# A change to a kernel

A Trainium2 kernel in Tile. Each change is traced through the code before it is run; then its result is given, and at the end why.

## The inputs

From the reference program:

~~~python
D_MODEL = 1024
BATCH = 1
SEQ = 1024
DEPTH = 1
GRID_W = 64
CTX_LEN = 256
HEAD_DIM = 64
NA_HEADS = 8
NA_WIDTH = NA_HEADS * HEAD_DIM
NA_WIN_H = 8
NA_WIN_W = 16
HY_WIDTH = D_MODEL // 2
HY_ORDER = 2
HY_SHORT = 3
HY_EMB = 33
HY_BANDS = (HY_EMB - 1) // 2
HY_FFN = 64
HY_FAST_DECAY = 0.3
HY_SLOW_DECAY = 1.5
HY_TARGET = 1e-2
HY_FILTER_SCALE = 0.008
HY_PROJ = (HY_ORDER + 1) * HY_WIDTH
FFN_HIDDEN = -(-(8 * D_MODEL) // (3 * 256)) * 256
N_MOD = 6
ROPE_THETA = 10000.0
RMS_EPS = 1e-6
NEG_INF = -1e30
IN_SPLITS = (NA_WIDTH, 2 * NA_WIDTH, 3 * NA_WIDTH, 3 * NA_WIDTH + HY_WIDTH,
             3 * NA_WIDTH + 2 * HY_WIDTH, 3 * NA_WIDTH + HY_PROJ, 3 * NA_WIDTH + HY_PROJ + D_MODEL)
IN_WIDTH = 3 * NA_WIDTH + HY_PROJ + 2 * D_MODEL
kernel_name = 'hybrid_na_hyena_dit_block'
_drawn_inputs = setup_inputs
def setup_inputs(seed: int = 0) -> dict:
    key = jax.random.key(seed)
    ks = jax.random.split(key, 32)
    f32 = jnp.float32
    def nrm(k, shape, scale):
        return jax.random.normal(k, shape, f32) * scale
    return {
        'x': nrm(ks[0], (BATCH, SEQ, D_MODEL), 1.0),
        'c': nrm(ks[1], (BATCH, D_MODEL), 1.0),
        'ctx': nrm(ks[2], (BATCH, CTX_LEN, D_MODEL), 1.0),
        'c_ctx': nrm(ks[3], (D_MODEL,), 1.0),
        'w_ada': nrm(ks[4], (DEPTH, D_MODEL, N_MOD * D_MODEL), D_MODEL ** -0.5),
        'b_ada': nrm(ks[5], (DEPTH, N_MOD * D_MODEL), 0.02),
        'norm1_g': 1.0 + nrm(ks[6], (DEPTH, D_MODEL), 0.02),
        'norm2_g': 1.0 + nrm(ks[7], (DEPTH, D_MODEL), 0.02),
        'w_in': nrm(ks[8], (DEPTH, D_MODEL, IN_WIDTH), D_MODEL ** -0.5),
        'na_rpb': nrm(ks[9], (DEPTH, NA_HEADS, 2 * NA_WIN_H - 1, 2 * NA_WIN_W - 1), 0.1),
        'hy_conv_w': nrm(ks[10], (DEPTH, HY_SHORT, HY_PROJ), HY_SHORT ** -0.5),
        'hy_conv_b': nrm(ks[11], (DEPTH, HY_PROJ), 0.02),
        'hy_ffn_w1': nrm(ks[12], (DEPTH, HY_EMB, HY_FFN), HY_EMB ** -0.5),
        'hy_ffn_b1': nrm(ks[13], (DEPTH, HY_FFN), 0.1),
        'hy_ffn_w2': nrm(ks[14], (DEPTH, HY_FFN, HY_FFN), HY_FFN ** -0.5),
        'hy_ffn_b2': nrm(ks[15], (DEPTH, HY_FFN), 0.1),
        'hy_sin_freq': 1.0 + nrm(ks[16], (DEPTH, HY_FFN), 0.05),
        'hy_ffn_w3': nrm(ks[17], (DEPTH, HY_FFN, 2 * HY_ORDER * HY_WIDTH), HY_FILTER_SCALE),
        'hy_bias': nrm(ks[18], (DEPTH, HY_ORDER, HY_WIDTH), 0.2),
        'w_na_o': nrm(ks[19], (DEPTH, NA_WIDTH, D_MODEL), NA_WIDTH ** -0.5),
        'w_hy_o': nrm(ks[20], (DEPTH, HY_WIDTH, D_MODEL), HY_WIDTH ** -0.5),
        'w_out': nrm(ks[21], (DEPTH, D_MODEL, D_MODEL), D_MODEL ** -0.5),
        'ffn_w1': nrm(ks[22], (DEPTH, D_MODEL, FFN_HIDDEN), D_MODEL ** -0.5),
        'ffn_w3': nrm(ks[23], (DEPTH, D_MODEL, FFN_HIDDEN), D_MODEL ** -0.5),
        'ffn_w2': nrm(ks[24], (DEPTH, FFN_HIDDEN, D_MODEL), FFN_HIDDEN ** -0.5),
        'final_g': 1.0 + nrm(ks[25], (D_MODEL,), 0.02),
    }
def setup_inputs(seed=0):
    import zlib
    import numpy as np
    out = dict(_drawn_inputs(seed))
    spreads = {}
    factors = {'norm1_g': 3.081, 'norm2_g': 6.051, 'na_rpb': 8.0, 'final_g': 2.835}
    for name, (base, spread) in spreads.items():
        noise = np.random.default_rng([zlib.crc32(name.encode()), seed]).standard_normal(out[name].shape)
        drawn = base * np.exp(spread * noise) if base else spread * noise
        out[name] = __import__('jax').numpy.asarray(drawn.astype(out[name].dtype))
    for name, factor in factors.items():
        out[name] = (out[name] * factor).astype(out[name].dtype)
    return out
~~~

## The kernel

This version passes the check below. Parts that the changes do not touch are left out, as marked.

~~~python
import math
from contextlib import ExitStack
import numpy as np
import concourse.bass as bass
import concourse.tile as tile
from concourse import mybir
from concourse.masks import make_identity
F32 = mybir.dt.float32
F32R = mybir.dt.float32r
AF = mybir.ActivationFunctionType
ALU = mybir.AluOpType
AX = mybir.AxisListType
PSUM = bass.MemoryType.PSUM
DRAM = bass.MemoryType.DRAM
P = 128
D = 1024
T = 1024
TC = 256
# ... lines 19 to 36 left out
def _constants():
# ... lines 38 to 43 left out
    for ci, ks in enumerate(CLASSES):
        for j, kk in enumerate(ks):
            th = TWO_PI * np.mod(n1 * (16 * k1 + kk + 0.5), 2048.0) / 2048.0
# ... lines 47 to 50 left out
            inv[ci, :, j, 0], inv[ci, :, j, 1], inv[ci, :, j, 2] = c.T, -s.T, s.T
    out["dft_f"], out["dft_i"] = fwd, inv
    L = T
# ... lines 54 to 59 left out
    out["feat"] = np.ascontiguousarray(np.concatenate([z.T, z[rev].T], 0))
    lo, hi = math.log(1e-2) / 1.5, math.log(1e-2) / 0.3
    deltas = np.abs(np.linspace(lo, hi, 512, dtype=f32))
    tr = t[rev].copy()
    tr[0] = 1000.0
    out["rates"] = np.ascontiguousarray(deltas.reshape(2, 1, 256))
    out["times"] = np.ascontiguousarray(-np.stack([t, tr], -1).reshape(8, P, 2).transpose(1, 0, 2))
    tok = np.arange(T)
    rows, cols = (tok // 64).astype(f32), (tok % 64).astype(f32)
    invf = (f32(10000.0) ** (-np.arange(16, dtype=f32) / f32(16))).astype(f32)
    cs, sn = np.zeros((P, T), f32), np.zeros((P, T), f32)
    for p in range(P):
        d = p % 64
        ang = ((rows if d < 32 else cols) * invf[d % 16]).astype(f32).astype(np.float64)
        cs[p] = np.cos(ang)
        sn[p] = np.sin(ang) * (-1.0 if d % 32 < 16 else 1.0)
    out["rope"] = np.stack([cs, sn])
    return out
def _layout(i):
    A = lambda n: np.asarray(i[n])
    C = np.ascontiguousarray
    out = {}
    out["x"] = C(A("x")[0])
# ... lines 83 to 88 stand in the diff
    out["w_in"] = C(A("w_in")[0].reshape(8, P, 40, P).transpose(2, 1, 0, 3)).reshape(40, P, D)
    rp = np.zeros((8, RPB_LEN), np.float32)
    rp[:, RPB_FRONT:RPB_FRONT + 480].reshape(8, 15, 32)[:, :, :31] = A("na_rpb")[0]
    win = np.full((8, 2, 4, P, 12, 32), NEG, np.float32)
    for rb in range(2):
        for cb in range(4):
            for q in range(P):
                r, c = q // 16, q % 16
                k0 = min(max(8 * rb + r - 4, 0), 8) - 4 * rb
                c0 = min(max(16 * cb + c - 8, 0), 48) - CBASE[cb]
                at = RPB_FRONT - 32 * r - c + 32 * (7, 3)[rb] + COFF[cb]
                grid = rp[:, at:at + 384].reshape(8, 12, 32)
                win[:, rb, cb, q, k0:k0 + 8, c0:c0 + 16] = grid[:, k0:k0 + 8, c0:c0 + 16]
    out["rpb"] = win.reshape(8, 2, 4, P, 384)
    out["cw"] = C(np.concatenate([A("hy_conv_w")[0], A("hy_conv_b")[0][None]], 0).reshape(4, 12, P).transpose(2, 1, 0))
    mlp = np.zeros((P, 2 * P + 3), np.float32)
    for j in range(2):
        r = slice(64 * j, 64 * j + 64)
        mlp[33 * j:33 * j + 33, r] = A("hy_ffn_w1")[0]
        mlp[r, P + 64 * j:P + 64 * j + 64] = A("hy_ffn_w2")[0]
        for n, k in enumerate(("hy_ffn_b1", "hy_ffn_b2", "hy_sin_freq")):
            mlp[r, 2 * P + n] = A(k)[0]
    out["mlp"] = mlp
    out["fw3"] = C(A("hy_ffn_w3")[0].reshape(64, 2, D).transpose(1, 0, 2)).reshape(P, D)
    out["hbias"] = C(A("hy_bias")[0].reshape(1, 2, 2, 256))
    for n, s in (("w_na_o", "wna"), ("w_hy_o", "why")):
        out[s] = C(A(n)[0].reshape(4, P, 8, P).transpose(2, 1, 0, 3)).reshape(8, P, 512)
    out["wout"] = C(A("w_out")[0].reshape(8, P, D))
    for n, s in (("ffn_w1", "w1"), ("ffn_w3", "w3")):
        out[s] = C(A(n)[0].reshape(8, P, NH, P).transpose(2, 1, 0, 3)).reshape(NH, P, D)
    out["w2"] = C(A("ffn_w2")[0].reshape(NH, P, D))
    out["fg"] = C(A("final_g")[None])
    return out
def _merged(*gens):
    live = [[g, n, 0] for g, n in gens]
    while live:
        live.sort(key=lambda e: (e[2] + 0.5) / e[1])
        e = live[0]
        try:
            n = next(e[0])
        except StopIteration:
            live.remove(e)
            continue
        n = 1 if n is None else n
        e[2] += n
        yield n
def _merge(*gens):
    for _ in _merged(*gens):
        pass
class Block:
    def __init__(self, tc, a, out, dump=None):
# ... lines 140 to 148 stand in the diff
    def split(self, hi, lo, src):
        self.nc.scalar.copy(hi, src)
        self.nc.vector.tensor_sub(lo, src, hi.bitcast(F32))
    def weights(self, pool, src, n=D, tag="w"):
        nc = self.nc
        raw = pool.tile([P, D], F32, tag=tag + "r", name=tag + "r")[:, :n]
        nc.sync.dma_start(raw, src)
        hi = pool.tile([P, D], F32R, tag=tag + "h", name=tag + "h")[:, :n]
        lo = pool.tile([P, D], F32R, tag=tag + "l", name=tag + "l")[:, :n]
        self.split(hi, lo, raw)
        return hi, lo
    def gemm(self, ps, w, x, nk, width=512, pos=0, pin=False):
        nc = self.nc
        (wh, wl), (xh, xl) = w, x
        n = 3 * nk
        i = 0
        for k in range(nk):
            for ww, xx in ((wl, xh), (wh, xl), (wh, xh)):
                mm = nc.tensor.matmul(ps, ww[:, k * P:(k + 1) * P], xx[:, k, pos:pos + width],
                                      start=(i == 0), stop=(i == n - 1))
                if pin:
                    self.tc.keep_in_program_order(mm)
                i += 1
    def setup(self, pool):
        nc, a = self.nc, self.a
        self.ident = pool.tile([P, P], F32, name="ident")
        make_identity(nc, self.ident)
        self.eps = pool.tile([P, 1], F32, name="eps")
# ... lines 177 to 206 stand in the diff
        nc.scalar.activation(std, ssq, AF.Sqrt, bias=self.eps, scale=1.0 / D)
        r = pool.tile([P, n], F32, tag=tag, name=tag)
        nc.vector.reciprocal(r, std)
        return r
    def turned(self, psf, xs, k):
        pt = psf.tile([P, 512], F32, tag="f", name="hT_ps")
        for j, x in enumerate(xs):
# ... lines 214 to 236 stand in the diff
            xs.append(x)
        def normed(j0, n, tag):
            for j in range(j0, j0 + n):
                junk = pool.tile([P, D], F32, tag="junk", name="junk", bufs=1)
                sq = nc.scalar.activation(junk, xs[j], AF.Square, accum_out=ssq[:, j:j + 1])
                if j0:
                    self.tc.keep_in_program_order(sq)
            r = self.rstd(pool, ssq[:, j0:j0 + n], n, tag)
            for j in range(n):
                x = xs[j0 + j]
                if j % 2 and not j0:
                    nc.scalar.activation(x, x, AF.Copy, scale=r[:, j:j + 1])
                else:
                    nc.vector.tensor_scalar_mul(x, x, r[:, j:j + 1])
        mlp = self.filter_hidden(mp, hid, psf)
# ... lines 252 to 279 stand in the diff
        self.modulated(pool, psf, xs[8:], 2, self.mod1[:, 1], hcT[0], hcT[1])
        yield
    def filter_hidden(self, pool, hid, psf):
        nc, a = self.nc, self.a
        m = pool.tile([P, 2 * P + 3], F32, name="mlp")
        nc.scalar.dma_start(m, a["mlp"])
        z = pool.tile([P, T], F32, name="feat")
        nc.scalar.dma_start(z[0:66], a["feat"])
        w1, w2, col = m[0:66, 0:P], m[:, P:2 * P], m[:, 2 * P:]
        for w, src, b, dst in ((w1, z[0:66], 0, z), (w2, z, 1, hid)):
            arg = pool.tile([P, T], F32, tag="farg", name="farg", bufs=1)
            kf = pool.tile([P, T], F32, tag="fkf", name="fkf", bufs=1)
            for h in range(2):
                sl = slice(h * 512, (h + 1) * 512)
                ps = psf.tile([P, 512], F32, tag="f", name="mlp_ps")
                self.tc.keep_in_program_order(nc.tensor.matmul(ps, w, src[:, sl], start=True, stop=True))
                nc.vector.tensor_scalar(arg[:, sl], ps, col[:, b:b + 1], col[:, 2:3], op0=ALU.add, op1=ALU.mult)
            nc.vector.tensor_scalar(kf, arg, 1.0 / TWO_PI, MAGIC, op0=ALU.mult, op1=ALU.add)
            nc.vector.tensor_scalar(kf, kf, MAGIC, None, op0=ALU.subtract)
            nc.vector.scalar_tensor_tensor(arg, kf, -C1, arg, op0=ALU.mult, op1=ALU.add)
            nc.vector.scalar_tensor_tensor(arg, kf, -C2, arg, op0=ALU.mult, op1=ALU.add)
# ... lines 301 to 303 left out
    def filters(self, pool, psf, hid, w3):
        nc, a = self.nc, self.a
        for hf in range(2):
            rates = pool.tile([P, 256], F32, tag="rates", name="rates", bufs=1)
            nc.sync.dma_start(rates, a["rates"][hf].broadcast_to((P, 256)))
            for o in range(2):
                v = [pool.tile([P, 4, 2, 256], F32, tag="v8", name="fv") for _ in range(2)]
                c0 = o * 512 + hf * 256
                for n2 in range(0, 8, 2):
                    dec, ps = [], []
                    for j in range(2):
                        dec.append(pool.tile([P, 512], F32, tag="dec", name="dec", bufs=2))
                        for n in range(2):
                            nc.scalar.activation(dec[j][:, n * 256:(n + 1) * 256], rates, AF.Exp,
                                                 scale=self.times[:, n2 + n, j:j + 1])
                        ps.append(psf.tile([P, 512], F32, tag="f", name="filt_ps"))
                    for n in range(2):
                        for j in range(2):
                            mm = nc.tensor.matmul(ps[j][:, n * 256:(n + 1) * 256],
                                                  hid[64 * j:64 * j + 64, (n2 + n) * P:(n2 + n + 1) * P],
                                                  w3[64 * j:64 * j + 64, c0:c0 + 256], start=True, stop=True)
# ... lines 325 to 334 left out
                nc.vector.scalar_tensor_tensor(v[0][0:1, 0, 0, :], b, 2.0 ** -10, v[0][0:1, 0, 0, :],
                                               op0=ALU.mult, op1=ALU.add)
# ... lines 337 to 392 left out
        ps = psf.tile([P, 512], F32, tag="f", name="dft_ps")
# ... lines 394 to 397 left out
    def conv(self, pool, psf, psc, o, hf):
# ... lines 399 to 432 left out
        def combine(ci, pb, bp):
# ... lines 434 to 443 left out
            if ci % 2:
# ... lines 445 to 451 left out
                nc.vector.scalar_tensor_tensor(w[:, 1], eb[:, 1], cb, ea[:, 1], op0=ALU.mult, op1=ALU.add)
                nc.vector.scalar_tensor_tensor(d[:, 1], eb[:, 1], -cb, ea[:, 1], op0=ALU.mult, op1=ALU.add)
                be = math.pi * (2 * kap + 1) / 8
                t = math.tan(be)
                nc.vector.scalar_tensor_tensor(w[:, 2:4, 0, :], d[:, :, 1, :], -t, d[:, :, 0, :], op0=ALU.mult, op1=ALU.add)
                nc.vector.scalar_tensor_tensor(w[:, 2:4, 1, :], d[:, :, 0, :], t, d[:, :, 1, :], op0=ALU.mult, op1=ALU.add)
# ... lines 458 to 460 left out
        for st in range(7):
            n = 0
            if 1 <= st < 5:
                us[st - 1] = list(spectra())
            if 2 <= st < 6:
                pbs[st - 2] = inverse(ys.pop(st - 2))
            if st >= 3:
                combine(st - 3, *pbs.pop(st - 3))
                n += 2 if st % 2 else 7
            if st < 4:
                parts()
                n += 1.9 if st % 2 else 5.4
            if 1 <= st < 5:
                ys[st - 1] = product(st - 1, us.pop(st - 1))
# ... lines 475 to 482 left out
        nc.vector.scalar_tensor_tensor(y[:, 2:4], w2[:, 2:4, 0, :], c2, w0[:, 2:4, 0, :], op0=ALU.mult, op1=ALU.add)
        nc.vector.tensor_sub(fl(w0[:, 0:2]), fl(w0[:, 0:2]), fl(w2[:, 0:2]))
        nc.vector.scalar_tensor_tensor(fl(w0[:, 2:4]), fl(w2[:, 2:4]), -c2, fl(w0[:, 2:4]), op0=ALU.mult, op1=ALU.add)
# ... lines 486 to 493 left out
        for c in range(2):
            st = self.stg.tile([P, T], F32, tag="o", name="yhT")
            for h in range(2):
                ps = psf.tile([P, 512], F32, tag="f", name="yh_ps")
                for n in range(4):
                    nc.tensor.transpose(ps[:, n * P:(n + 1) * P], y[:, 4 * h + n, c * P:(c + 1) * P], self.ident)
                nc.scalar.copy(st[:, h * 512:(h + 1) * 512], ps)
            nc.gpsimd.dma_start(self.yhd[2 * hf + c], st)
        yield 0.1
    def tokens(self, psc, src, n, dst):
        nc = self.nc
        for h in range((n + 3) // 4):
            m = min(4, n - 4 * h)
            ps = psc.tile([P, 512], F32, tag="c", name="tm_ps")
            for j in range(m):
                nc.tensor.transpose(ps[:, j * P:(j + 1) * P], src[:, (4 * h + j) * P:(4 * h + j + 1) * P], self.ident)
# ... lines 510 to 526 stand in the diff
            elif f < 12:
                nc.scalar.copy(st[:, sl], pt)
            elif f < 24:
                c0, c1, c2, cb = (self.cw[:, f - 12, n:n + 1] for n in range(4))
                nc.scalar.activation(st[:, sl], pt, AF.Identity, bias=cb, scale=c1)
                def tap(d0, d1, src, c):
                    nc.vector.scalar_tensor_tensor(st[:, d0:d1], src, c, st[:, d0:d1], op0=ALU.mult, op1=ALU.add)
                with self.tc.high_priority():
                    if h == 0:
                        edge = self.stg.tile([P, 1], F32, tag="edge", name="edge")
                        nc.vector.tensor_copy(edge, ps[0][:, 511:512])
                        ps.append(edge)
                        tap(1, 512, ps[0][:, 0:511], c0)
                        tap(0, 511, ps[0][:, 1:512], c2)
                    else:
                        tap(512, 513, ps[1], c0)
                        tap(513, T, ps[2][:, 0:511], c0)
                        tap(511, T - 1, ps[2], c2)
            else:
                nc.scalar.activation(st[:, sl], pt, AF.Copy if f < 32 else AF.Sigmoid)
        def finish(f, w, st):
            if 4 <= f < 12:
                pc = psc.tile([P, 512], F32, tag="c", name="ctx_ps")
                self.gemm(pc[:, 0:TC], w, hcT, 8, TC)
            for t in turn:
                self.tokens(psc, *t)
            turn.clear()
            if f < 8:
                nc.gpsimd.dma_start(self.qkd[f], st)
            elif f < 12:
                turn.append((st, 8, self.vd.rearrange("(n p) c -> p n c", p=P)[:, :, (f - 8) * P:(f - 7) * P]))
            elif f < 24:
                g, cc = (f - 12) // 4, f % 4
                turn.append((st, 8, (self.zd[0] if g == 0 else self.hxd[g - 1])[cc // 2][:, :, (cc % 2) * P:(cc % 2 + 1) * P]))
            else:
                nc.gpsimd.dma_start(self.gd[f - 24], st)
            if 4 <= f < 12:
                sc = self.stc.tile([P, TC], F32, tag="oc", name="projc")
                nc.scalar.copy(sc, pc[:, 0:TC])
                if f < 8:
# ... lines 567 to 573 stand in the diff
                    with self.tc.high_priority():
                        self.ready[f] = self.weights(wpool, self.a["w_in"][f])
            ws = [self.ready.pop(f) for f in group]
            sts = [self.stg.tile([P, T], F32, tag="o", name="proj") for _ in group]
            pss = [[] for _ in group]
            for h in range(2):
                for f, w, st, ps in zip(group, ws, sts, pss):
                    half(f, w, st, ps, h)
                    if self.fine:
                        if h:
# ... lines 584 to 591 stand in the diff
                for f, w, st in zip(group, ws, sts):
                    self.left -= 1
                    finish(f, w, st)
                    yield
    def attention(self, pool, kpool, prep, psums):
        nc, a = self.nc, self.a
        pin = self.tc.keep_in_program_order
        rope = [kpool.tile([P, T], F32, name=f"rope{j}") for j in range(2)]
        for j in range(2):
            nc.sync.dma_start(rope[j], a["rope"][j])
        vg = self.vd.rearrange("(r c) f -> r c f", c=64)
        nbias = 4
        bias = [kpool.tile([P, 640], F32, name=f"bias{i}") for i in range(nbias)]
        for b in bias:
            nc.vector.memset(b[:, 0:256], 0.0)
        swap = [i ^ 16 for i in range(32)]
        tiles = {}
        def turned(nm, src, sl, by_window):
            x = prep.tile([P, 512], F32, tag="raw", name=nm + "raw", bufs=2)
            nc.sync.dma_start(x, src[:, sl])
            s = prep.tile([P, 512], F32, tag="shuf", name="shuf", bufs=1)
            nc.vector.stream_shuffle(s, x, swap)
            yield x
            for y, t in ((x, rope[0]), (s, rope[1])):
                t = t[:, sl]
                if by_window:
                    t = t.rearrange("p (r c i) -> p c r i", c=4, i=16)
                    y = y.rearrange("p (c r i) -> p c r i", c=4, i=16)
                nc.vector.tensor_tensor(y, y, t, op=ALU.mult)
            nc.vector.tensor_add(x, x, s)
            yield x
        def values_of(pr):
            fs = slice(pr * P, (pr + 1) * P)
# ... lines 625 to 632 left out
        def keys(pr):
            tl = tiles[pr]
            tl["kr"] = [prep.tile([P, T], F32R, tag=n, name=n, bufs=2) for n in ("krh", "krl")]
            x = self.stg.tile([P, 4, P], F32, tag="tm", name="kcraw")[:, 0:2].rearrange("p a b -> p (a b)")
            nc.sync.dma_start(x, self.kcd[pr])
            tl["kc"] = [prep.tile([P, TC], F32R, tag=n, name=n, bufs=2) for n in ("kch", "kcl")]
            self.split(*tl["kc"], x)
            for h in range(2):
                sl = slice(512 * h, 512 * h + 512)
                for n, x in enumerate(turned("k", self.qkd[4 + pr], sl, False)):
                    if n:
                        self.split(tl["kr"][0][:, sl], tl["kr"][1][:, sl], x)
                    yield
        def queries(pr, h):
            for nm, x in zip(("q", "qr"), turned("q", self.qkd[pr], slice(512 * h, 512 * h + 512), True)):
                q = [prep.tile([P, 512], F32R, tag=nm + n, name=nm + n, bufs=2) for n in "hl"]
                self.split(*q, x)
                tiles[pr][nm].append(q)
# ... lines 651 to 662 left out
        def scores(it, pr, rb, cb):
# ... lines 664 to 676 left out
            order = ((1, 0), (0, 1), (0, 0))
# ... lines 678 to 724 left out
        for it in range(len(items) + 2):
# ... lines 726 to 728 left out
            pt = pst.tile([P, 1536], F32, tag="t", name="pt_ps")
# ... lines 730 to 739 left out
    def pairs_done(self, pr, rb, cb):
        if cb == 3:
            self.rows_done.append((pr, rb))
        if self.ya is not None:
            for pr, rb in self.rows_done:
                sl = slice(512 * rb, 512 * rb + 512)
                self.split(self.ya[0][:, pr, sl], self.ya[1][:, pr, sl], self.yrow[pr][:, sl])
            self.rows_done.clear()
    def hyena_out(self, pool, wpool, ps1):
# ... lines 749 to 751 left out
        for c in range(4):
            for h in range(2):
                sl = slice(h * 512, (h + 1) * 512)
                raw = self.stg.tile([P, 4, P], F32, tag="tm", name="yhraw").rearrange("p a b -> p (a b)")
# ... lines 756 to 759 left out
        for f in range(8):
            g = self.stg.tile([P, T], F32, tag="o", name="ghy")
            nc.sync.dma_start(g, self.gd[8 + f])
            for h in range(2):
                sl = slice(h * 512, (h + 1) * 512)
# ... lines 765 to 772 left out
    def ada_rows(self, pool, psf):
# ... lines 774 to 776 left out
        def sums(r, pair):
            for n, part in enumerate(pair):
                for h in range(2):
                    acc = pool.tile([P, 512], F32, tag="aacc", name="aacc", bufs=2)
                    for k in range(8):
# ... lines 782 to 784 left out
                        c = self.cs[:, 2 * k:2 * k + 1]
                        if k:
                            nc.vector.scalar_tensor_tensor(acc, w, c, acc, op0=ALU.mult, op1=ALU.add)
# ... lines 788 to 791 left out
                    for j in range(2):
                        g = 64 * h + 32 * j
                        nc.tensor.matmul(ps[g:g + 32, 0:256], ones, acc[:, 256 * j:256 * j + 256], start=True,
                                         stop=True, tile_position=(0, g))
                    rs = r[64 * h:64 * h + 64, 256 * n:256 * n + 256]
                    nc.vector.tensor_add(rs, ps[64 * h:64 * h + 64, 0:256], rs)
        for pair in ((3, 4), (2, 5)):
            r = pool.tile([P, 512], F32, tag="arow", name="arow", bufs=1)
            nc.gpsimd.memset(r, 0.0)
            for n, part in enumerate(pair):
                for j in range(4):
                    at = part * D + 256 * j
                    nc.gpsimd.dma_start(r[32 * j:32 * j + 1, 256 * n:256 * n + 256], a["b_ada"][0:1, at:at + 256])
            yield from sums(r, pair)
            for n, part in enumerate(pair):
# ... lines 807 to 809 left out
            if pair[0] == 3:
                pt = psf.tile([P, 512], F32, tag="f", name="ada_t")
                for j in range(4):
                    nc.tensor.transpose(pt[:, j * P:(j + 1) * P], r[:, j * P:(j + 1) * P], self.ident)
                v = pt.rearrange("p (n h g q) -> p n q g h", n=2, h=2, g=4)[:, :, 0]
                cols = lambda t: t.rearrange("p (g h) -> p g h", h=2)
                nc.vector.tensor_copy(cols(self.mod2[:, 1, :]), v[:, 0])
                nc.vector.scalar_tensor_tensor(cols(self.mod2[:, 0, :]), v[:, 1], 1.0, cols(self.ng[:, 1, :]),
                                               op0=ALU.add, op1=ALU.mult)
    def run(self):
        tc, nc, a = self.tc, self.nc, self.a
        with ExitStack() as top:
# ... lines 822 to 824 left out
            dt = lambda n, s: dr.tile(list(s), F32, name=n)
# ... lines 826 to 829 left out
            self.yhd = [dt(f"yh{c}", (P, T)) for c in range(4)]
            self.qkd = [dt(f"qk{c}", (P, T)) for c in range(8)]
            self.kcd = [dt(f"kc{c}", (P, TC)) for c in range(4)]
            self.vd = dt("vtok", (T, 512))
            self.vcd = dt("vctok", (TC, 512))
            self.x1d = [dt(f"x1d{j}", (P, D)) for j in range(8)]
            self.g2d = {n: [dt(f"g{n}_{c}", (P, 512)) for c in range(NH // 2)] for n in range(1, 8)}
            self.hyd = [dt(f"hyo{c}", (P, T)) for c in range(8)]
            self.modd = {j: dt(f"mod{j}", (1, D)) for j in range(2, 6)}
            self.gd = [dt(f"gate{c}", (P, T)) for c in range(16)]
            self.setup(cpool)
            rows = top.enter_context(ExitStack())
            with ExitStack() as s1:
                E0, E1 = rows.enter_context, s1.enter_context
                h1 = E0(tc.tile_pool(name="hT1", bufs=1))
                wpool = _Bufs(E0(tc.tile_pool(name="w", bufs=2)), wr=1)
# ... lines 846 to 852 stand in the diff
                psc = banks.enter_context(tc.tile_pool(name="psc", bufs=1, space=PSUM))
                psf = banks.enter_context(tc.tile_pool(name="psf", bufs=5, space=PSUM))
                first = ExitStack()
                fpool0 = first.enter_context(tc.tile_pool(name="filt0", bufs=1, side="right"))
# ... lines 857 to 871 stand in the diff
                        fgen = self.filters(_Bufs(fp, t4=1, mat=2, a=2, b=4), psf, hid, w3)
                        yield from _merged((fgen, 97), (self.ada_rows(fp, psf), 39))
                    first.close()
                    with tc.tile_pool(name="conv", bufs=4, side="right") as cp, \
                            tc.tile_pool(name="conv8", bufs=4, side="right") as c8:
                        cp = _Bufs(cp, {"v8": c8}, t4=2, bp=2)
                        for o in range(2):
                            for hf in range(2):
                                yield from self.conv(cp, psf, psc, o, hf)
                    self.fine = True
                for _ in _merged((side(), SIDE), (proj, 39)):
# ... lines 883 to 889 left out
                next(attention)
                for _ in range(AHEAD):
                    next(proj)
                banks.close()
                self.pinned = True
                while self.left:
                    next(attention)
                    next(proj)
                self.ya = [t.rearrange("p (c h) t -> p c (h t)", h=2) for t in new(h1, "ya")]
                for _ in attention:
                    next(hyena, None)
                for _ in hyena:
                    pass
                att.close()
            with ExitStack() as s3:
                E3 = s3.enter_context
                g1 = self.stg.tile([P, D], F32, tag="o", name="g1")
                nc.gpsimd.dma_start(g1, self.modd[2].broadcast_to((P, D)))
                psf = E3(tc.tile_pool(name="psf3", bufs=8, space=PSUM))
                with ExitStack() as s5:
                    xt = lambda p, js: [p.tile([P, D], F32, name=f"x1_{j}") for j in js]
                    xp = s5.enter_context(tc.tile_pool(name="x1b", bufs=1, side="right"))
                    x1b = xt(xp, range(4, 8))
                    raw = xp.tile([P, 8, 512], F32, name="h2raw")
# ... lines 914 to 916 left out
                    with tc.tile_pool(name="w4b", bufs=3, side="right") as mp:
                        with tc.tile_pool(name="w4", bufs=2, side="right") as wp:
                            last = self.mix(wp, wpool, mp, psf, g1, x1)
                        rows.close()
                        wa = _Bufs(E3(tc.tile_pool(name="wA", bufs=1)), wr=2, oh=5, ol=5, p=8, t=9)
# ... lines 922 to 945 left out
                with tc.tile_pool(name="wA2", bufs=2, side="right") as wb:
# ... lines 947 to 949 left out
    def mix(self, wp, wo, mp, psf, g1, x1):
        nc, a = self.nc, self.a
        gs = []
        load = lambda f: self.weights(wo, a["wna"][f], 512) if f < 8 else None
        after = load(0)
        for f in range(8):
            wn, after = after, load(f + 1)
            raw = wp.tile([P, D], F32, tag="wor4", name="wor", bufs=2)
# ... lines 958 to 962 left out
            for h in range(2):
                sl = slice(h * 512, (h + 1) * 512)
# ... lines 965 to 983 left out
    def rows(self, psf, x1, gs, j, name):
# ... lines 985 to 987 left out
        for h in range(2):
            sl = slice(h * 512, (h + 1) * 512)
# ... lines 990 to 1005 left out
    def sums(self, wa, psf, xs, raw, h2):
        nc = self.nc
        for k in range(4):
            b = []
            for kk in (k, k + 4):
                pt = psf.tile([P, 512], F32, tag="f", name="hT_ps")
# ... lines 1012 to 1016 left out
                nc.scalar.activation(h, pt, AF.Identity, bias=self.mod2[:, 1, kk:kk + 1],
                                     scale=self.mod2[:, 0, kk:kk + 1])
# ... lines 1019 to 1036 left out
    def product(self, ps, w, x, start=True, stop=True, pin=False):
# ... lines 1038 to 1045 left out
    def raw_weight(self, wa, src, bufs=None):
        raw = wa.tile([P, D], F32, tag="wr", name="wr", bufs=bufs)
        self.nc.sync.dma_start(raw, src)
        return raw
    def ffn_early(self, wa, psf, h2, pairs):
        nc, a = self.nc, self.a
        for i in range(pairs):
            ws, ps = [], []
            for n in ("w1", "w3"):
                with self.tc.high_priority():
                    raw = self.raw_weight(wa, a[n][i])
# ... lines 1057 to 1071 left out
    def ffn_up(self, wa, wb, psf, h2):
        nc, a = self.nc, self.a
        count = [0]
        def times(ps, src, n, start=True, stop=True):
            count[0] += 1
            self.product(ps, self.operand(wb if count[0] % 4 == 0 else wa, src), h2[n], start, stop)
        def quad(i, n, act):
            p1 = self.early.get((i, n))
            new = lambda: wa.tile([P, 512], F32, tag="t", name="t")
# ... lines 1081 to 1125 left out
        for i in (first, *range(first), *range(first + 1, NH // 2)):
            left = {}
# ... lines 1128 to 1146 left out
    def ffn_down(self, wa, pool, psf):
# ... lines 1148 to 1157 left out
        def load(q, i, pin=True):
            sl = slice(512 * (q % 2), 512 * (q % 2) + 512)
            d = nc.sync.dma_start(w2[i][:, q, :], a["w2"][i + N * (q // 2)][:, sl])
            if pin:
                self.tc.keep_in_program_order(d)
        def product(n, ps, src, start, stop, loads=lambda i: ()):
            rest = []
            for i in range(N):
                early = n == 1 and i < AHEAD
                ahead = ExitStack()
# ... lines 1168 to 1173 left out
                if early:
                    if i % 2 == 0:
                        raw = wa.tile([P, D], F32, tag="wr", name="wr")
# ... lines 1177 to 1199 left out
        banks = lambda nm: [psf.tile([P, 512], F32, tag="f", name=nm) for _ in range(4)]
        held = lambda nm: [pool.tile([P, 512], F32, name=f"{nm}_{j}") for j in range(4)]
# ... lines 1202 to 1230 left out
        for t, src in ((fg, a["fg"].broadcast_to((P, D))), (g2, self.modd[5].broadcast_to((P, D)))):
# ... lines 1232 to 1249 left out
    def close(self, wa, pool, c, src, j, h, g2, fg=None):
        nc = self.nc
        sl = slice(512 * h, 512 * h + 512)
# ... lines 1253 to 1262 left out
    def finish(self, pool, cs, ssqs, j, fg):
        nc = self.nc
        b, r = (pool.tile([P, 1], F32, tag=t, name=t, bufs=8) for t in ("rb", "r3"))
        nc.vector.tensor_scalar(b, ssqs[0], 1.0 / D, EPS, op0=ALU.mult, op1=ALU.add)
        nc.scalar.activation(r, ssqs[1], AF.Sqrt, bias=b, scale=1.0 / D)
        nc.vector.reciprocal(r, r)
        for n, (h, c) in enumerate(cs.items()):
            sl = slice(512 * h, 512 * h + 512)
            if n:
                nc.vector.scalar_tensor_tensor(c, c, r, fg[:, sl], op0=ALU.mult, op1=ALU.mult)
            else:
                nc.scalar.activation(c, c, AF.Copy, scale=r)
            nc.sync.dma_start(self.out[j * P:(j + 1) * P, sl], c)
# ... lines 1276 to 1282 left out
        self.pool, self.others, self.bufs = pool, others or {}, bufs
    def tile(self, shape, dtype, tag, name, bufs=None):
        return self.others.get(tag, self.pool).tile(shape, dtype, tag=tag, name=name, bufs=self.bufs.get(tag, bufs))
# ... lines 1286 to 1298 left out
~~~

## The check

Each version is built for the chip and then run in the instruction-level simulator with its race detector on. The run must end, and the outputs must be finite and agree with the reference within bounds. A version can fail by a data race, a semaphore race, a deadlock, NaN or inf, wrong values, a read of memory that it has not written, or a refusal by the build. The simulator fills memory that was never written with NaN and refuses most reads of bytes that still belong to an earlier tile. Tile gives a tile its slot at its first write; tiles of one tag take their slots in the order in which the code first writes them, while other ready work may be reordered; a deadlock over slots is found when the kernel is built.

## Change 1, to the kernel above

~~~diff
--- before.py
+++ after.py
@@ -83,6 +83,7 @@
     out["ctx"] = C(A("ctx")[0])
     out["cc"] = C(np.stack([A("c")[0].reshape(8, P).T, A("c_ctx").reshape(8, P).T], -1))
     out["w_ada"] = C(A("w_ada")[0].reshape(8, P, 6144))
+    out["w_ada1"] = C(A("w_ada")[0, :, :2 * D].reshape(8, P, 2, 8, P).transpose(3, 1, 0, 2, 4)).reshape(8, P, 2048)
     out["b_ada"] = C(A("b_ada")[0][None])
     out["bcol"] = C(A("b_ada")[0, :2 * D].reshape(2, 8, P).transpose(2, 0, 1))
     out["ng"] = C(np.stack([A("norm1_g")[0].reshape(8, P).T, A("norm2_g")[0].reshape(8, P).T], 1))
@@ -140,9 +141,8 @@
         self.tc, self.nc, self.a, self.out = tc, tc.nc, a, out
         self.ready = {}
         self.early = {}
-        self.turns = {}
         self.fine = self.pinned = False
-        self.left = 40
+        self.left = 36
         self.yrow = {}
         self.rows_done = []
         self.ya = None
@@ -177,30 +177,28 @@
         nc.vector.memset(self.eps, EPS)
         cc = pool.tile([P, 8, 2], F32, name="cc")
         nc.sync.dma_start(cc, a["cc"])
-        self.cs = pool.tile([P, 48], F32, name="cs")
-        nc.vector.memset(self.cs[:, 16:], 0.0)
-        nc.scalar.activation(self.cs[:, 0:16], cc.rearrange("p k w -> p (k w)"), AF.Silu)
+        self.cs = pool.tile([P, 16], F32, name="cs")
+        nc.scalar.activation(self.cs, cc.rearrange("p k w -> p (k w)"), AF.Silu)
         self.ng = pool.tile([P, 2, 8], F32, name="ng")
         self.bcol = pool.tile([P, 2, 8], F32, name="bcol")
         self.cw = pool.tile([P, 12, 4], F32, name="cw")
         self.times = pool.tile([P, 8, 2], F32, name="times")
         self.mod1 = pool.tile([P, 2, 2, 8], F32, name="mod1")
         self.mod2 = pool.tile([P, 2, 8], F32, name="mod2")
-    def ada_early(self, pool, psf, ps):
-        nc = self.nc
-        b = pool.tile([P, 512], F32, tag="htmp", name="msb", bufs=3)
-        nc.scalar.copy(b[:, 0:256], ps[:, 0:256])
-        nc.vector.tensor_copy(b[:, 256:512], ps[:, 256:512])
-        pt = psf.tile([P, 512], F32, tag="f", name="ada_t")
-        for j in range(4):
-            nc.tensor.transpose(pt[:, j * P:(j + 1) * P], b[:, j * P:(j + 1) * P], self.ident)
-        v = pt.rearrange("p (k s j w) -> p s w j k", k=4, s=2, j=2)
-        cols = lambda t: t.rearrange("p (j k) -> p j k", j=2)
-        for w in range(2):
-            sh, sc = cols(self.mod1[:, w, 1, :]), cols(self.mod1[:, w, 0, :])
-            nc.vector.tensor_tensor(sh, v[:, 0, w], cols(self.bcol[:, 0, :]), op=ALU.add)
-            nc.vector.tensor_tensor(sc, v[:, 1, w], cols(self.bcol[:, 1, :]), op=ALU.add)
-            nc.vector.scalar_tensor_tensor(sc, sc, 1.0, cols(self.ng[:, 0, :]), op0=ALU.add, op1=ALU.mult)
+    def ada_block(self, pool, psf, w, k, cs, sel):
+        nc = self.nc
+        ps = psf.tile([P, 512], F32, tag="f", name="ada_ps")
+        for n in range(8):
+            j = n % 4
+            nc.tensor.matmul(ps[32 * j:32 * j + 32, 0:256], cs[:, n], w[:, n], start=(n < 4), stop=(n >= 4),
+                             tile_position=(0, 32 * j))
+        b = pool.tile([P, 256], F32, tag="msb", name="msb", bufs=2)
+        nc.vector.tensor_copy(b, ps[:, 0:256])
+        for n in range(2):
+            nc.tensor.matmul(ps[:, 256 + 2 * n:258 + 2 * n], b[:, n * P:(n + 1) * P], sel, start=True, stop=True)
+        nc.vector.tensor_scalar(self.mod1[:, :, 1, k], ps[:, 256:258], self.bcol[:, 0, k:k + 1], None, op0=ALU.add)
+        nc.vector.tensor_scalar(self.mod1[:, :, 0, k], ps[:, 258:260], self.bcol[:, 1, k:k + 1],
+                                self.ng[:, 0, k:k + 1], op0=ALU.add, op1=ALU.mult)
     def rstd(self, pool, ssq, n, tag):
         nc = self.nc
         std = pool.tile([P, n], F32, tag=tag + "s", name=tag + "s")
@@ -214,23 +212,27 @@
             self.nc.tensor.transpose(pt[:, j * P:(j + 1) * P], x[:, k * P:(k + 1) * P], self.ident)
         return pt
     def modulated(self, pool, psf, xs, n, mod, hi, lo, raw=None):
-        nc = self.nc
-        ahead, self.turns = self.turns, {}
         for k in range(8):
-            pt = ahead[k] if k in ahead else self.turned(psf, xs, k)
-            h = raw[:, k, :] if raw is not None else pool.tile([P, 512], F32, tag="htmp", name="htmp", bufs=3)
-            if k % 2:
-                nc.vector.tensor_scalar(h[:, :n * P], pt[:, :n * P], mod[:, 0, k:k + 1], mod[:, 1, k:k + 1],
-                                        op0=ALU.mult, op1=ALU.add)
-            else:
-                nc.scalar.activation(h[:, :n * P], pt[:, :n * P], AF.Identity, bias=mod[:, 1, k:k + 1],
-                                     scale=mod[:, 0, k:k + 1])
-            self.split(hi[:, k, :], lo[:, k, :], h[:, :n * P])
-    def hidden(self, pool, wpool, mp, hid, w3, hT, hcT, psf):
+            self.chunk(pool, self.turned(psf, xs, k), n, mod, hi, lo, k, raw)
+    def chunk(self, pool, pt, n, mod, hi, lo, k, raw=None):
+        nc = self.nc
+        h = raw[:, k, :] if raw is not None else pool.tile([P, 512], F32, tag="htmp", name="htmp", bufs=3)
+        if k % 2:
+            nc.vector.tensor_scalar(h[:, :n * P], pt[:, :n * P], mod[:, 0, k:k + 1], mod[:, 1, k:k + 1],
+                                    op0=ALU.mult, op1=ALU.add)
+        else:
+            nc.scalar.activation(h[:, :n * P], pt[:, :n * P], AF.Identity, bias=mod[:, 1, k:k + 1],
+                                 scale=mod[:, 0, k:k + 1])
+        self.split(hi[:, k, :], lo[:, k, :], h[:, :n * P])
+    def hidden(self, pool, wpool, h1, mp, hid, w3, hT, hcT, psf, group):
         nc, a = self.nc, self.a
         xs = []
         ssq = pool.tile([P, 10], F32, name="ssq1")
-        ps = psf.tile([P, 512], F32, tag="f", name="ada_ps")
+        cs = pool.tile([P, 8, 32], F32, name="csp")
+        nc.vector.memset(cs, 0.0)
+        nc.vector.tensor_copy(cs[:, :, 0:2], self.cs.rearrange("p (k w) -> p k w", w=2))
+        sel = pool.tile([P, 2], F32, name="sel")
+        nc.vector.tensor_reduce(sel, self.ident.rearrange("p (j r) -> p r j", j=4)[:, 0:2, :], axis=AX.X, op=ALU.add)
         def load(j):
             x = pool.tile([P, D], F32, tag="x", name="x", bufs=8)
             nc.sync.dma_start(x, a["x"][j * P:(j + 1) * P, :] if j < 8 else a["ctx"][(j - 8) * P:(j - 7) * P, :])
@@ -252,28 +254,42 @@
         next(mlp)
         for n in ("ng", "bcol", "cw", "times"):
             nc.scalar.dma_start(getattr(self, n), a[n])
+        nc.vector.tensor_scalar(self.bcol[:, 1, :], self.bcol[:, 1, :], 1.0, None, op0=ALU.add)
+        for j in range(4):
+            load(j)
+        blocks, raws = [], {}
+        def block(k):
+            if k % 2 == 0:
+                w = h1.tile([P, 2, 8, 256], F32, tag="hTl" if k % 4 else "hTh", name="wada")
+                blocks.extend((w[:, 0], w[:, 1]))
+            nc.sync.dma_start(blocks[k].rearrange("p a b -> p (a b)"), a["w_ada1"][k])
+        for k in range(4):
+            block(k)
+            raws[k] = pool.tile([P, D], F32, tag="x", name="wr", bufs=8)
+            nc.sync.dma_start(raws[k], a["w_in"][group[k]])
+        normed(0, 4, "rstd1")
+        turns = [self.turned(psf, xs[0:4], 0)]
         for k in range(8):
-            w = pool.tile([P, 2048], F32, tag="wada", name="wada", bufs=3)
-            nc.sync.dma_start(w, a["w_ada"][k, :, 0:2048])
-            for j in range(4):
-                nc.tensor.matmul(ps[32 * j:32 * j + 32, :], self.cs[:, 2 * k:2 * k + 32], w[:, j * 512:(j + 1) * 512],
-                                 start=(k == 0), stop=(k == 7), tile_position=(0, 32 * j))
-            if 1 <= k < 5:
-                load(k - 1)
-            if k == 5:
-                normed(0, 4, "rstd1")
-        self.ready[4] = self.weights(wpool, a["w_in"][4])
-        for k in range(2):
-            self.turns[k] = self.turned(psf, xs[0:4], k)
-        self.ada_early(pool, psf, ps)
-        for j in range(4, 10):
-            load(j)
-        nc.gpsimd.dma_start(w3, a["fw3"])
-        self.modulated(pool, psf, xs[0:4], 4, self.mod1[:, 0], *hT[0])
-        self.ready[5] = self.weights(wpool, a["w_in"][5])
+            self.ada_block(pool, psf, blocks[k], k, cs, sel)
+            if 1 <= k <= 4:
+                block(k + 3)
+            if k < 7:
+                turns.append(self.turned(psf, xs[0:4], k + 1))
+            self.chunk(pool, turns[k], 4, self.mod1[:, 0], *hT[0], k)
+            if k < 4:
+                self.ready[group[k]] = [(wpool if k < 2 else pool).tile([P, D], F32R, tag=t, name=t, bufs=2)
+                                        for t in ("wh", "wl")]
+                self.split(*self.ready[group[k]], raws[k])
+            if k == 6:
+                for j in range(4, 10):
+                    load(j)
+                nc.gpsimd.dma_start(w3, a["fw3"])
+            if k < 7:
+                yield
         normed(4, 4, "rstd1b")
         next(mlp)
         yield
+        hT.append([h1.tile([P, 8, 512], F32R, tag=n, name="hT" + n[-1]) for n in ("hTh", "hTl")])
         self.modulated(pool, psf, xs[4:8], 4, self.mod1[:, 0], *hT[1])
         normed(8, 2, "rstd1c")
         yield
@@ -510,17 +526,20 @@
             st = self.stg.tile([P, 4, P], F32, tag="tm", name="tm")
             nc.scalar.copy(st[:, :m].rearrange("p a b -> p (a b)"), ps[:, :m * P])
             nc.gpsimd.dma_start(dst[:, 4 * h:4 * h + m], st[:, :m])
-    def project(self, groups, wpool, psg, psc, hT, hcT, between, then):
+    def project(self, groups, wpool, xpool, psg, psc, psf, hT, hcT, between, then):
         nc = self.nc
         count = [0]
         chunks = [f for g in groups for f in g]
         turn = []
         def half(f, w, st, ps, h):
-            sl = slice(h * 512, (h + 1) * 512)
             count[0] += 1
             pt = psg[0 if self.pinned else count[0] % 2].tile([P, 512], F32, tag="g", name="in_ps")
             ps.append(pt)
             self.gemm(pt, w, hT[h], 8, 512, 0, self.pinned)
+            out(f, st, ps, h)
+        def out(f, st, ps, h):
+            sl = slice(h * 512, (h + 1) * 512)
+            pt = ps[-1]
             if f < 4:
                 nc.scalar.mul(st[:, sl].rearrange("p (c r i) -> p c r i", c=4, r=8),
                               pt.rearrange("p (r c i) -> p c r i", r=8, c=4), 0.125)
@@ -567,7 +586,30 @@
                     nc.gpsimd.dma_start(self.kcd[f - 4], sc)
                 else:
                     turn.append((sc, 2, self.vcd.rearrange("(n p) c -> p n c", p=P)[:, :, (f - 8) * P:(f - 7) * P]))
-        for group in groups:
+        def opening(group, sts):
+            banks = [p.tile([P, 512], F32, tag=t, name="in_ps") for p, t in
+                     ((psg[0], "g"), (psg[1], "g"), (psc, "c"), (psf, "f"))]
+            for k in range(8):
+                next(between)
+                for n, f in enumerate(group):
+                    if n > k:
+                        continue
+                    wh, wl = self.ready[f]
+                    for kk in (range(k + 1) if n == k else (k,)):
+                        for i, (ww, xx) in enumerate(((wl, 0), (wh, 1), (wh, 0))):
+                            nc.tensor.matmul(banks[n], ww[:, kk * P:(kk + 1) * P], hT[0][xx][:, kk, :],
+                                             start=(kk == i == 0), stop=(kk == 7 and i == 2))
+            for f, st, pt in zip(group, sts, banks):
+                out(f, st, [pt], 0)
+            next(between)
+            for f, st in zip(group, sts):
+                half(f, self.ready.pop(f), st, [], 1)
+                finish(f, None, st)
+            next(between)
+        sts = [(self.stg if n < 2 else xpool).tile([P, T], F32, tag="o", name="proj", bufs=2) for n in range(4)]
+        opening(groups[0], sts)
+        yield
+        for group in groups[1:]:
             i = chunks.index(group[-1]) + 1
             for f in (*group, *chunks[i:i + 1]):
                 if f not in self.ready:
@@ -584,8 +626,6 @@
                             self.left -= 1
                             finish(f, w, st)
                         yield
-                if group is groups[0]:
-                    next(between)
                 if group is groups[-1] and not h:
                     then()
             if not self.fine:
@@ -846,7 +886,7 @@
                 self.stg = E0(tc.tile_pool(name="stg", bufs=2))
                 h0 = E1(tc.tile_pool(name="hT0", bufs=1))
                 new = lambda p, m: [p.tile([P, 8, 512], F32R, tag=n, name=m + n[-1]) for n in ("hTh", "hTl")]
-                hT = [new(p, "hT") for p in (h0, h1)]
+                hT = [new(h0, "hT")]
                 psg = [E1(tc.tile_pool(name="psg", bufs=1, space=PSUM))]
                 banks = ExitStack()
                 psg.append(banks.enter_context(tc.tile_pool(name="psg2", bufs=1, space=PSUM)))
@@ -857,15 +897,14 @@
                 hid = fpool0.tile([P, T], F32, name="hid")
                 w3 = fpool0.tile([P, D], F32, name="fw3")
                 hcT = [fpool0.tile([P, 8, TC], F32R, name=n) for n in ("hcTh", "hcTl")]
-                order = [[4, 5]] + [[f] for f in list(range(6, 24)) + list(range(4)) + list(range(32, 40)) + list(range(24, 30))]
+                order = [list(range(4))] + [[f] for f in list(range(4, 24)) + list(range(32, 40)) + list(range(24, 30))]
                 order.append([30, 31])
                 self.stc = first.enter_context(tc.tile_pool(name="stc", bufs=2, side="right"))
                 with tc.tile_pool(name="mlp", bufs=1, side="right") as mp:
                     with tc.tile_pool(name="x0", bufs=1, side="right") as xp:
-                        hidden = self.hidden(xp, wpool, mp, hid, w3, hT, hcT, psf)
-                        next(hidden)
+                        hidden = self.hidden(xp, wpool, h1, mp, hid, w3, hT, hcT, psf, order[0])
                         hyena = self.hyena_out(h0, wpool, psg[0])
-                        proj = self.project(order, wpool, psg, psc, hT, hcT, hidden, lambda: next(hyena))
+                        proj = self.project(order, wpool, xp, psg, psc, psf, hT, hcT, hidden, lambda: next(hyena))
                         next(proj)
                 def side():
                     with tc.tile_pool(name="filt", bufs=3, side="right") as fp:
~~~

### Trace

1. Hunks in order.
- `_layout`: new DRAM input `w_ada1`, (8, 128, 2048).
- `__init__`: drops `turns`; `left` 40 → 36.
- `setup`: `cs` shrinks to [P,16]; `ada_early` becomes `ada_block` (psf tag "f", tag "msb").
- `modulated` is split into `chunk`; `hidden` gains `csp`, `sel`, `h1`, `group`.
- `hidden` body: `wada` tiles in h1 tags hTh/hTl; raw weights in tag "x"; a yield per chunk; `hT[1]` made late.
- `project`: `half`/`out` split, `opening` over four PSUM banks, `sts` partly in `xpool`.
- `run`: `hT` starts with one entry, order changes, the early `next(hidden)` goes.

2. Layout of `w_ada1`. `reshape(8, P, 2, 8, P).transpose(3, 1, 0, 2, 4)` gives (k, p, kk, s, q), so a row is kk*256 + s*128 + q. `blocks[k]` is [P, 8, 256], and `w[:, n]` is contraction chunk n with shift columns 0:128 and scale columns 128:256 of output chunk k. `csp[:, n, 0:2]` takes `self.cs` at 2n+w. The operands match.

3. `ada_block` in PSUM. n=0..3 write quadrants 0..3 with start; n=4..7 add into the same quadrants, cols 0:256. The Trainium skill's PSUM page makes `first_mm` clear bank × written quadrant, so starting quadrant 1 leaves quadrant 0's bits alone. The 32-column `cs[:, n]` writes all 128 rows, zeros included, so `b` is fully written. `sel[p, r]` sums `ident` over p = 32j+r, hence 1 where p%32 == r; `b.T @ sel` adds the four quadrants into [128,2]. Do these starts destroy anything? The second clears bits of the bank, not data, and cols 0:256 were copied out already. The same-bank PE and DVE accesses touch one tile, which Tile orders.

4. Modulation values. Shift: `mod1[:, :, 1, k] = ps[:, 256:258] + bcol[:, 0, k]`. Scale: (ps + bcol1) * ng, with `bcol[:, 1, :]` raised by 1.0 once after its DMA. That is (1+scale)*g, as in the old code. `ng` and `bcol` are loaded before the loop. Each DVE op has one PSUM tensor and SBUF pointer scalars: legal. The printed `self.cs` use in `ada_rows`, `2 * k:2 * k + 1`, stays below 16.

5. Slots hTh/hTl, one each, 16 KiB: `[P,2,8,256]` F32 and `[P,8,512]` F32R are equal in size. Blocks 0,1 use hTh; 2,3 hTl; 4,5 hTh; 6,7 hTl. `block(k+3)` at k=1 makes block 4 after `ada_block(1)`, the last reader of the first tile. At k=3 block 6 follows `ada_block(3)`. Block 7 comes at k=4, before use at 7. `hT[1]` is created after `ada_block(7)`. No cyclic wait arises: the sync DMA of block 4 waits on work needing only earlier loads.

6. Tag "x", 8 slots: x0-3 and four raws fill it. Loads 4..9 stand at k=6, after `turned(..., 7)` and after the splits of raws (k<4). All eight slots can be freed by work already traced.

7. Tag "f", 5 banks. `banks[3]` takes one at its first write, k=3, and holds it to `out`. Iteration k also has turns[k], ada_ps and turns[k+1]: four at most. At k=7 the two `mlp_ps` follow releases of earlier tiles. Could first-write order trap a slot? Every needed release depends on tiles earlier in order, so it does not.

8. Yields against `opening`. `hidden` yields at k=0..6 (7), after `normed(4,4)` (8), after `hT[1]` (9), after the context (10). `opening` calls 8 + 1 + 1 = 10. At trip k chunks 0..k exist and `ready[group[k]]` was set before yield k. Trip 0: bank 0, kk=0. Trip 3: banks 0-2 do kk=3, bank 3 catches up 0..3. Trip 7: all do kk=7, with stop at i=2. Each bank gets 24 matmuls with one start, the same three products as `gemm`.

9. After the loop, `out` reads all four banks, then `half(..., 1)` uses psg[1], psg[0] in turn, whose first occupants have been read. `hT[1]` exists because call 9 appended it to the shared list. For f<4 `finish` ignores `w=None`. In later groups `ps[-1]` is the newest tile in both halves: ps is [pt0, edge, pt1] at h=1, so the `ps[1]`, `ps[2]` taps still match.

10. Counts. `opening` does four chunks without decrementing; 20+8+6+2 = 36 remain, equal to `left`. The `(proj, 39)` denominator is unchanged though 36 steps remain, and the stopping lines after it are left out, so the remaining count there is undetermined. Order: f=4..11, which read `hcT`, take 8 later steps instead of 7; conv's inputs 12..23 move one step later. No printed line shows a read preceding its write.

11. Space while x0 is open, per partition in bytes: constants 1248; h1 32768; w 20480; stg 12352; h0 32768; filt0 24576; stc 2048; mlp 13344. x0: x 32768, wh/wl 16384, o 8192, csp 1024, msb 2048, htmp 6144, junk 4096, sel 32, ssq and rstd about 256 = 70944. Sum 210528 against about 212992 (208 KiB). It fits by about 2.4 KiB on the printed tiles.

12. x0 closes after `next(proj)`. Its `wh/wl` and `o` tiles have had their last uses traced by then: `ready.pop` and the `qkd` DMA in `finish`. Releases depend on those accessors, so the "filt" pool must wait for them.

13. Weighing. The riskiest new access is the DMA of block 4 over the hTh slot, closed by its place after `ada_block(1)` and by release on accessors. The narrow SBUF margin and the unseen merge stop remain as residual risks. Nothing printed fails, so the forecast is a pass.

Verdict before the run: it passes the check (chance of passing: 81 in 100).

### Result

The version passed the check.

## Why change 1 passed

A near version deadlocked:

~~~text
DeadlockException: Deadlock detected!
Tile wr_1059 (needed by I-1060, InstDMACopy from kernel.py::155) is waiting for a slot of tag 'wr' (without tag= or offset=, a tile's tag is its name) of pool 'w' (bufs=1); all of that tag's slots are held by wr_1053.
Tile wh_1055 (needed by I-1057, InstTensorCopy from kernel.py::150) is waiting for a slot of tag 'wh' (without tag= or offset=, a tile's tag is its name) of pool 'w' (bufs=2); all of that tag's slots are held by wh_337, wh_341.
Tile wl_351 (needed by I-352, InstDMACopy from kernel.py::163) is waiting for a slot of tag 'wl' (without tag= or offset=, a tile's tag is its name) of pool 'x0' (bufs=1); all of that tag's slots are held by wl_347.
[cut]
~~~

From that version to this one:

~~~diff
--- before.py
+++ after.py
@@ -158,9 +158,4 @@
         self.split(hi, lo, raw)
         return hi, lo
-    def weights_in_place(self, pools, src):
-        hi, lo = (p.tile([P, D], F32R, tag=t, name=t) for p, t in zip(pools, ("wh", "wl")))
-        raw = lo.bitcast(F32)
-        self.nc.sync.dma_start(raw, src)
-        return hi, lo, raw
     def gemm(self, ps, w, x, nk, width=512, pos=0, pin=False):
         nc = self.nc
@@ -271,5 +266,6 @@
         for k in range(4):
             block(k)
-            raws[k] = self.weights_in_place((wpool if k < 2 else pool,) * 2, a["w_in"][group[k]])
+            raws[k] = pool.tile([P, D], F32, tag="x", name="wr", bufs=8)
+            nc.sync.dma_start(raws[k], a["w_in"][group[k]])
         normed(0, 4, "rstd1")
         turns = [self.turned(psf, xs[0:4], 0)]
@@ -282,6 +278,7 @@
             self.chunk(pool, turns[k], 4, self.mod1[:, 0], *hT[0], k)
             if k < 4:
-                self.split(*raws[k])
-                self.ready[group[k]] = raws[k][:2]
+                self.ready[group[k]] = [(wpool if k < 2 else pool).tile([P, D], F32R, tag=t, name=t, bufs=2)
+                                        for t in ("wh", "wl")]
+                self.split(*self.ready[group[k]], raws[k])
             if k == 6:
                 for j in range(4, 10):
@@ -610,5 +607,5 @@
                 finish(f, None, st)
             next(between)
-        sts = [(self.stg if n < 2 else xpool).tile([P, T], F32, tag="o", name="proj") for n in range(4)]
+        sts = [(self.stg if n < 2 else xpool).tile([P, T], F32, tag="o", name="proj", bufs=2) for n in range(4)]
         opening(groups[0], sts)
         yield
~~~

The easiest place to break was the x0 pool, opened with `bufs=1`. Chunks 2 and 3 both take their weights from it, and `opening` keeps both until `half(f, self.ready.pop(f), st, [], 1)`. Chunk 3's matmuls into `banks[3]` are written at trip 3, before chunk 2's last read in that later loop, so in code order two slots of `wh` and `wl` are live together.

The passing kernel says so: `tile([P, D], F32R, tag=t, name=t, bufs=2)`. The near version's `weights_in_place` gave no `bufs`. Its message shows the result: `wl_351`, first written by I-352, waits for a `wl` slot of pool 'x0' (bufs=1), held by `wl_347`. The rule, that a tile waits until its tag's holder is released, comes from the message.

The rest of the cycle follows from the code and the slot order given in the check: chunk 2's matmuls from kk=4 on need `ada_ps` tiles of tag "f" that are first written after `banks[3]`, and `banks[3]` is first written with chunk 3's weights, so `wl_347` cannot be freed before `wl_351` is written. The waits on `wr_1053`, `wh_337` and `wh_341` in pool 'w' are likely consequences.

`sts` has a similar overlap in code order: `out(f, st, [pt], 0)` writes chunk 3's "o" tile before chunk 2's `finish`, and `bufs=2` covers it. The printed part of the message does not name that tag, and no run changes that half alone, so whether one "o" slot would deadlock is not shown. The raws now land in tag "x", whose eight slots hold `x` 0-3 and four raws.

On a chip. No chip run of this version is shown, and a pass in the simulator leaves that open.

The trace in hindsight. The forecast was right. Steps 6 to 9 carried most of it: eight "x" slots, at most four "f" banks in the loop, ten yields against ten calls, 24 matmuls per bank. Step 11 recounts to 210528 of about 212,800 bytes, about 2,300 spare. It counted two slots for x0's `wh`, `wl` and `o`, but only as space; no step asked whether one slot would deadlock, which is what the near version shows for `wl`. Step 12 covered their release at pool close, not their overlap. The pass settles the narrow space margin and, in the simulator, the unchanged 39 in the merge. Step 10 rested partly on left-out stopping lines, as it said. Its 36 steps are a count of chunks: once `self.fine` is set, a chunk yields once per half, so the number of steps can be larger.

To carry over. When a change keeps several weight or output tiles of one tag live across interleaved chunks, count those live before the first one's last read and compare with the `bufs` in force for that pool, including its default.
